# A change to a kernel

A Trainium2 kernel in raw Bass. Each change is traced through the code before it is run; then its result is given, and at the end why.

## The inputs

From the reference program:

~~~python
D_MODEL = 1024
BATCH = 1
SEQ = 256
DEPTH = 1
MEM_LEN = 256
MEM_HEADS = 4
MEM_HEAD_DIM = D_MODEL // MEM_HEADS
A_HEADS = 8
A_HEAD_DIM = 64
A_WIDTH = A_HEADS * A_HEAD_DIM
MOBA_BLOCK = 256
MOBA_TOPK = 3
B_HEADS = 4
B_QK_DIM = 64
B_V_DIM = 2 * B_QK_DIM
B_QK_WIDTH = B_HEADS * 2 * B_QK_DIM
B_WIDTH = B_HEADS * B_V_DIM
MIX_WIDTH = A_WIDTH + B_WIDTH
IN_WIDTH = 3 * A_WIDTH + 2 * B_QK_WIDTH + B_WIDTH
IN_SPLITS = [A_WIDTH, 2 * A_WIDTH, 3 * A_WIDTH, 3 * A_WIDTH + B_QK_WIDTH, 3 * A_WIDTH + 2 * B_QK_WIDTH]
N_ATT_HEADS = A_HEADS + B_HEADS
REL_BUCKETS = 32
REL_MAX_DIST = 128
D_FF = -(-8 * D_MODEL // (3 * 256)) * 256
Q_BLOCK = 128
EPS = 1e-6
NEG_INF = -1e30
DEPTH_2 = 2
N_A = DEPTH_2 // 2
N_B = DEPTH_2 - N_A
N_MEM = 256
HEAD_DIM = 64
RWKV_HEADS = 12
RWKV_DIM = RWKV_HEADS * HEAD_DIM
MEM_DIM = MEM_HEADS * HEAD_DIM
MIX_WIDTH_2 = RWKV_DIM + MEM_DIM
DECAY_LORA = 64
AAA_LORA = 64
MV_LORA = 32
GATE_LORA = 128
A_IN = RWKV_IN + MEM_DIM
MLA_HEADS = 12
def setup_inputs(seed=0):
    out = dict(first_inputs(seed))
    for name, value in second_inputs(seed + 1).items():
        if name != "x":
            out[name + "_2"] = value
    return out
def setup_inputs(seed=0):
    import zlib
    import numpy as np
    out = dict(_drawn_inputs(seed))
    spreads = {}
    factors = {'moba_out_g': 3.377,
     'diff_subln_g': 3.821,
     'cross_norm_g': 8.0,
     'mem_norm_g': 8.0,
     'ffn_norm_g': 3.448,
     'mem_norm_g_2': 8.0,
     'a_norm1_g_2': 2.951,
     'a_aaa_bias_2': 3.092,
     'a_lnx_g_2': 6.161,
     'a_lnx_b_2': 4.619,
     'a_norm2_g_2': 3.496,
     'kv_norm_g_2': 8.0,
     'kv_latent_g_2': 8.0,
     'b_norm1_g_2': 8.0,
     'b_q_norm_g_2': 8.0,
     'b_norm2_g_2': 4.796,
     'final_norm_g_2': 2.857}
    for name, (base, spread) in spreads.items():
        noise = np.random.default_rng([zlib.crc32(name.encode()), seed]).standard_normal(out[name].shape)
        drawn = base * np.exp(spread * noise) if base else spread * noise
        out[name] = __import__('jax').numpy.asarray(drawn.astype(out[name].dtype))
    for name, factor in factors.items():
        out[name] = (out[name] * factor).astype(out[name].dtype)
    return out
~~~

## The kernel

This version passes the check below. Parts that the changes do not touch are left out, as marked.

~~~python
import math
import numpy as np
import concourse.bass as bass
from concourse import mybir
F32 = mybir.dt.float32
F32R = mybir.dt.float32r
I32 = mybir.dt.int32
ACT = mybir.ActivationFunctionType
ALU = mybir.AluOpType
AX = mybir.AxisListType
P = 128
S = 256
NT = S // P
D = 1024
KT = D // P
FF = 2816
NPAIR = FF // 256
KB = 1024
NEG = -1e30
HUGE = 3e38
EPS = 1e-6
LNX_EPS = 64e-5
RING = 4
UNIT = 2048
# ... lines 25 to 30 left out
LEVELS = 5
# ... lines 32 to 36 left out
class Signal:
    def __init__(self, nc, name, step=1, **stages):
        self.sem, self.step = nc.alloc_semaphore(name), step
        self.first, self.count, at = {}, stages, 0
        for stage, n in stages.items():
            self.first[stage] = at
            at += n
    def at(self, stage, n):
        assert 0 <= n < self.count[stage], (stage, n)
        return self.sem, self.step * (self.first[stage] + n + 1)
    def all(self, stage):
        return self.at(stage, self.count[stage] - 1)
# ... lines 49 to 51 left out
    def at(self, chain, n):
        return self.chains[chain].at("all", n)
    def all(self, chain):
        return self.chains[chain].all("all")
    def of(self, chain):
        return self.chains[chain].sem
class Steps:
    def __init__(self, nc, engine, name):
        self.engine, self.sem, self.n = engine, nc.alloc_semaphore(name), 0
    def mark(self, instruction):
        instruction.then_inc(self.sem, 1)
        self.n += 1
        return self.n
    def so_far(self):
        return self.sem, self.n
JOBS = {}
# ... lines 68 to 90 left out
JOBS["kvu0"] = ("kv_w_up_2", 2, 0, 1024, (0, 1, 2, 3))
JOBS["kvu1"] = ("kv_w_up_2", 2, 1024, 512, (0, 1))
for _g, _w in ((0, 512), (1, 512), (2, 128)):
    JOBS[f"bq{_g}"] = ("b_q_up_2", 4, 512 * _g, _w, (0, 1))
for _g in range(2):
# ... lines 96 to 102 stand in the diff
    units, of = [], {}
    for name, job in JOBS.items():
        of[name] = []
# ... lines 106 to 119 left out
        w, nk, c0, width, _ = job
# ... lines 121 to 128 left out
GAINS = {n: (i, name, w) for i, (n, name, w) in enumerate((
    ("lambda", "diff_lambda", 256), ("moba", "moba_out_g", 512), ("sub", "diff_subln_g", P), ("lat", "kv_latent_g_2", 256),
    ("q", "b_q_norm_g_2", 512)))}
# ... lines 132 to 138 stand in the diff
    return channels.rearrange("p k (u t) -> p k u t", t=P)
def backwards(channels):
    return by_tile(channels)[:, :, :, ::-1]
LATENT_TURNS = [("k", 0, 2), ("k", 1, 7), ("k", 2, 2), ("k", 3, 4), ("k", 4, 2), ("k", 5, 5), ("q", 0, 4), ("q", 1, 2), ("q", 2, 5),
# ... lines 143 to 148 left out
class Kernel:
    def __init__(self, nc, t, out_dram, total_units):
        self.nc, self.t, self.out_dram = nc, t, out_dram
        self.units, self.of = schedule()
# ... lines 153 to 155 left out
    def signals(self):
# ... lines 157 to 161 left out
        self.loaded = [nc.alloc_semaphore(f"weights_loaded_{s}") for s in range(RING)]
        self.first_loaded = nc.alloc_semaphore("first_half_loaded")
        self.first_hi = nc.alloc_semaphore("first_half_hi")
        self.first_lo = nc.alloc_semaphore("first_half_lo")
        self.hi_done = nc.alloc_semaphore("weights_hi")
        self.lo_done = nc.alloc_semaphore("weights_lo")
        self.used = nc.alloc_semaphore("weights_used")
        self.io_x = nc.alloc_semaphore("x_loaded")
        self.io_mem = [nc.alloc_semaphore(f"mem_loaded_{n}") for n in range(2)]
        self.io_vectors = nc.alloc_semaphore("vectors_loaded")
        self.io_mix = nc.alloc_semaphore("first_gain_loaded")
        self.io_gain_rows = nc.alloc_semaphore("gain_rows_loaded")
        self.io_table = nc.alloc_semaphore("bias_table_loaded")
        self.io_lines = nc.alloc_semaphore("bias_lines_written")
        self.io_bias = {tag: nc.alloc_semaphore(f"bias_loaded_{tag}") for tag in ("a", "b")}
        self.io_const = nc.alloc_semaphore("constants_loaded")
        self.io_lora = nc.alloc_semaphore("lora_loaded")
        self.io_out = nc.alloc_semaphore("output_stored")
        self.io_gain = [nc.alloc_semaphore(f"gain_loaded_{b}") for b in range(2)]
        self.dve = Steps(nc, nc.vector, "dve_steps")
# ... lines 182 to 206 stand in the diff
        self.ch_hi = Signal(nc, "channels_hi", **turns)
        self.ch_lo = Signal(nc, "channels_lo", **turns)
        self.x_gained = Signal(nc, "channels_gained", mix=4, mem=4, mem2=4)
        self.x_kept = Signal(nc, "residual_kept", mix=4)
        rows = [n for n, j in JOBS.items() if len(j) == 5 and n not in RESIDUAL and n not in BY_CHANNELS and n[:3] != "ain"]
        self.tok0 = Signal(nc, "first_token_tile", **{n: 1 for n in rows})
# ... lines 213 to 220 stand in the diff
        self.raw_made = Signal(nc, "raw_channels", ain=11)
        each = {f"ff{n}": NPAIR for n in range(3)}
        self.gate_made = Signal(nc, "gates_made", **each)
        self.gate_scaled = Signal(nc, "gates_scaled", **each)
        self.up_scaled = Signal(nc, "values_scaled", **each)
        self.silu = Signal(nc, "silu", **each)
        self.hidden = Signal(nc, "hidden", **each)
        self.hid_hi = Signal(nc, "hidden_hi", **each)
        self.hid_lo = Signal(nc, "hidden_lo", **each)
# ... lines 230 to 247 left out
    def rw_signals(self):
# ... lines 249 to 259 left out
        both = 2 * LEVELS
# ... lines 261 to 289 left out
    def sb(self, name, shape, dtype=F32):
        return self.nc.alloc_sbuf_tensor(name, shape, dtype)
    def work(self, name, kb, shape, dtype=F32):
        size = 4 * int(np.prod(shape[1:]))
        assert kb * KB + size <= self.arena_size, (name, kb * KB + size, self.arena_size)
        return self.nc.alloc_sbuf_tensor_at(name, shape, dtype, offset=int(self.arena + kb * KB))
    def memory(self):
# ... lines 297 to 302 left out
        self.x, self.xn = self.sb("x", [P, KT, S]), self.sb("xn", [P, NT, D])
        at = nc.sbuf_base + (-nc.sbuf_base) % 64
# ... lines 305 to 311 left out
        self.gcols, self.gn1 = self.sb("gain_columns", [P, KT * len(CHANNEL_GAINS)]), self.sb("gain_columns_n1", [P, KT])
        self.R = self.sb("inverse_rms_rows", [P, 2, S])
        self.ones, self.mean_col = self.sb("ones", [P, P]), self.sb("mean_column", [P, 2])
        self.ch_ms, self.ch_rstd = self.sb("channel_mean_squares", [P, 8, 4]), self.sb("channel_inverse_rms", [P, 8, 4])
        self.ident, self.minus_half = self.sb("ident", [P, P]), self.sb("minus_half", [P, 16])
# ... lines 317 to 322 stand in the diff
        self.same_head, self.centring = self.sb("same_head", [P, P]), self.sb("centring", [P, P])
        self.lnx_eps, self.unit = self.sb("lnx_eps", [P, 1]), self.sb("unit", [P, C])
        self.omk, self.omm = self.sb("one_less_k_a", [P, RWB]), self.sb("one_less_mu", [P, SHB])
        self.middle = self.sb("middle_of_decays", [P, 2])
# ... lines 327 to 331 left out
        work = self.work
# ... lines 333 to 336 left out
        self.bank = [nc.alloc_psum_tensor(f"bank{b}", [P, 512], F32)[:, :] for b in range(8)]
# ... lines 338 to 352 left out
        self.OC = {n: (work(f"{n}_channels_hi", kb, [P, KT, S], F32R), work(f"{n}_channels_lo", kb + 8, [P, KT, S], F32R))
                   for n, kb in (("mixed", 64), ("bmix", 33))}
# ... lines 355 to 361 stand in the diff
        self.cross_kT = work("cross_kT", 8, [P, KT, S])
# ... lines 363 to 365 left out
        self.mk_rows = [work(f"mem_k_rows_{n}", 64 + 2 * n, [P, NT, S]) for n in range(2)]
# ... lines 367 to 373 stand in the diff
        self.sh, self.qmT = work("shifted", 48, [P, SHB, S]), work("memory_queries", 94, [P, 2, S])
        self.kk, self.lr = work("removal_key", 68, [P, RWB, S]), work("learning_rate", 74, [P, RWB, S])
# ... lines 376 to 405 left out
    def job_rows(self, name, tok):
        _, _, c0, width, _ = JOBS[name]
# ... lines 408 to 425 left out
    def turned_blocks(self, stage, n):
        m = TURNS[stage][n][2]
        blocks = self.bank[self.turn_bank(stage, n)][:, 0:m * P].rearrange("p (k t) -> p k t", k=m)
        return blocks[:, :, ::-1] if stage == "mixed" and n < 2 else blocks
    def gain_cols(self, name, b=None):
        c0 = CHANNEL_GAINS[name][0]
        return self.gcols[:, c0:c0 + KT] if b is None else self.gcols[:, c0 + b:c0 + b + 1]
# ... lines 433 to 438 left out
    def rstd_cols(self, stage):
        if stage in ROW_NORMS:
            return self.row_rstd[:, ROW_NORMS.index(stage), :]
        return self.ch_rstd[:, CH_NORMS.index(stage), 0:2]
# ... lines 443 to 454 left out
    def in_turn(self, tag, i):
        n, step, _ = ATTENTIONS[tag]
# ... lines 457 to 481 left out
        at, w = {"a": (0, 64), "b": (512, P), "c": (0, 256), "l": (0, 64)}.get(tag, (RW, 64))
# ... lines 483 to 485 left out
    def exps(self, tag, j):
        n, step, _, _, total, _ = self.attention(tag)
# ... lines 488 to 499 left out
    def latent_heads(self, n):
        which, pair, _ = LATENT_TURNS[n]
        return (self.k96 if which == "k" else self.q96)[:, 2 * pair:2 * pair + 2, :]
    def scale_of(self, tag):
        return {"c": 0.0625, "l": float(QK) ** -0.5}.get(tag, 0.125)
    def col(self, name, b):
# ... lines 506 to 512 stand in the diff
    COL_OF[_n] = ROWS_LOADED
# ... lines 514 to 542 left out
def tensor_program(k):
    nc, PE, bank, ident = k.nc, k.nc.tensor, k.bank, k.ident[:, :]
    def matmul(out, lhs, rhs, start, stop):
        return nc.tensor.matmul(out, lhs, rhs, start=start, stop=stop)
    def warm(n, b):
        for _ in range(n):
            nc.tensor.transpose(bank[b][:, 0:P], ident, ident)
    def turns(stage, groups, *after):
        for sem, value in after:
# ... lines 552 to 561 left out
        if (stage, n, low) not in known:
# ... lines 563 to 565 left out
        if (stage, part, kk, low) not in known:
            known.add((stage, part, kk, low))
            PE.wait_ge(*(k.x_lo if low else k.x_hi).at(stage, KT * part + kk))
    PASSES = ((0, k.w_hi), (0, k.w_lo), (1, k.w_hi))
    def product(name, i, x, turned=None, split=None):
        u, k0, n = k.of[name][i]
        _, _, _, _, _, width, pitch = k.units[u]
        banks, first, final = JOBS[name][4], i == 0, i == len(k.of[name]) - 1
        s, segs = u % RING, [(c, min(512, width - c)) for c in range(0, width, 512)]
        PE.wait_ge(k.hi_done, u + 1)
        for tok in range(NT):
# ... lines 577 to 591 left out
    def first_pass(n, kks, p_, x, start=False, final=False):
        low, w = PASSES[p_]
# ... lines 594 to 616 left out
        first_pass(1, range(4), 1, x, final=True).then_inc(k.used, 1)
# ... lines 618 to 620 left out
    def channel_block(out, u, cols, k0, n, pitch, x, start, stop, turned=None, split=None):
        s = u % RING
        for p_, (low, w) in enumerate(PASSES):
# ... lines 624 to 634 left out
        _, _, _, _, _, width, pitch = k.units[u]
        first, final, tiles = i == 0, i == len(k.of[name]) - 1, width // P
# ... lines 637 to 649 left out
    def mean_squares(stage):
        PE.wait_ge(*k.sums.all(stage))
        for j in range(2 if stage == "n1" else 1):
            for tok in range(NT):
                c = 2 * j + tok
                m = matmul(bank[7][:, c:c + 1], k.R[:, j, tok * P:(tok + 1) * P], k.mean_col[:, 0:1], True, True)
        m.then_inc(k.ms.sem, 1)
# ... lines 657 to 670 left out
    def heads_turned(stage, blocks, banks=(4, 5, 6, 7), freed=()):
# ... lines 672 to 807 left out
        for tok in range(NT):
# ... lines 809 to 852 left out
    def feed_forward(n):
        name, stage = f"ff{n}", f"ffn{n}"
        def gates_and_values(pair, i):
            u, k0, nk = k.of[name][2 * pair + i]
            par = pair % 2
            PE.wait_ge(k.lo_done, u + 1)
            for j in range(2):
                for c in range(2):
                    m = channel_block(bank[2 * par + j][:, c * S:(c + 1) * S], u, 256 * j + P * c, k0, nk, 512, X,
                                      i == 0 and c == 0, i == c == 1, split=(stage, 0))
                if i == 1 and j == 0:
                    m.then_inc(k.gate_made.sem, 1)
# ... lines 865 to 872 stand in the diff
                for p_ in (0, 2, 1):
                    low, w = PASSES[p_]
                    if p_:
                        PE.wait_ge(*(k.hid_lo.at(name, pair) if low else (k.lo_done, u + 1)))
# ... lines 877 to 880 left out
                m.then_inc(k.used, 1)
                return
            PE.wait_ge(k.lo_done, u + 1)
            PE.wait_ge(*k.hid_hi.at(name, pair))
            for m_ in range(KT):
                for p_, (low, w) in enumerate(PASSES):
                    if m_ == 0 and low:
                        PE.wait_ge(*k.hid_lo.at(name, pair))
# ... lines 889 to 895 left out
        for pair in range(NPAIR):
# ... lines 897 to 912 left out
    def way_part(name, i, tiles, kks, start, final=False, ready=None):
        u, k0, _ = k.of[name][i]
# ... lines 915 to 954 left out
        which, pair, b = LATENT_TURNS[n]
        for sem, value in freed:
            PE.wait_ge(sem, value)
        rows = k.kcat if which == "k" else k.qr
        for j, (h, tok) in enumerate((h, tok) for h in (2 * pair, 2 * pair + 1) for tok in range(NT)):
# ... lines 960 to 986 left out
    def way_out(kk, blocks, first=False, final=False):
        i, at = divmod(kk, 4)
# ... lines 989 to 1012 left out
    def latent_attention():
        _, _, spans, off, total, _ = k.attention("l")
# ... lines 1015 to 1047 left out
        way_out(3, range(4)).then_inc(k.used, 1)
        latent_pair(5)
        way_out(4, range(4))
        way_out(5, range(4), final=True).then_inc(k.used, 1)
    latent_attention()
# ... lines 1053 to 1082 stand in the diff
    def decays_and_rates(m_):
        for b in range(2 * m_, 2 * m_ + 2) if m_ < 3 else ():
            if b == 0:
                PE.wait_ge(k.io_lora, 64)
                PE.wait_ge(*k.r_kept.all("n1"))
                PE.wait_ge(*k.shifted.at("sh", SHIFTED.index(18)))
# ... lines 1089 to 1288 left out
def vector_program(k):
    nc, V, bank = k.nc, k.nc.vector, k.bank
# ... lines 1291 to 1299 left out
        s, cols = u % RING, slice(n * UNIT // 4, (n + 1) * UNIT // 4)
        assert split["n"] == u
        V.wait_ge(k.hi_done, u + 1)
        low = V.tensor_tensor(k.w_lo[:, s, cols], k.w_raw[:, s, cols], k.w_hi[:, s, cols].bitcast(F32), ALU.subtract)
# ... lines 1304 to 1310 left out
        for tok in range(NT):
# ... lines 1312 to 1316 left out
        hi, low = k.turn_target(stage)
# ... lines 1318 to 1323 left out
        tok, k0, m = TURNS[stage][n]
# ... lines 1325 to 1328 left out
    def gained_lo(stage, n, rows):
        hi, low = k.turn_target(stage)
        tok, k0, m = TURNS[stage][n]
        cols = (slice(None), slice(k0, k0 + m), slice(tok * P, (tok + 1) * P))
# ... lines 1333 to 1345 left out
    def rows_of(name):
        _, _, _, width, banks = JOBS[name]
# ... lines 1348 to 1351 left out
        for c in range(0, width, 512):
            w = min(512, width - c)
            rows, made = k.job_rows(name, 0)[:, c:c + w], bank[banks[c // 512]][:, 0:w]
# ... lines 1355 to 1358 left out
    def heads_kept(name):
        for n in range(2) if name[:2] == "in" else (1,):
            V.wait_ge(*((k.used, k.of[name][-1][0] + 1) if n else k.blocks.at(name, 0)))
            made = k.product_bank(name, n).rearrange("p (k t) -> p k t", k=2)
            if name[:2] == "in":
                V.wait_ge(*k.r_kept.all("mix"))
                heads, R = k.job_heads(name, n), k.R[:, 0:1, :].to_broadcast((P, 2, S))
                if int(name[2]) % 3 == 0:
                    heads, made, R = backwards(heads), by_tile(made), by_tile(R)
                V.tensor_tensor(heads, made, R, ALU.mult).then_inc(k.kept_v.sem, 1)
            else:
                V.tensor_copy(k.job_heads(name, n), made).then_inc(k.kept_v.sem, 1)
# ... lines 1371 to 1373 left out
    def split_lo(stage, part, b):
        hi, low = k.split_target(stage, part)
        V.wait_ge(*k.x_hi.at(stage, KT * part + b))
        V.scalar_tensor_tensor(out=low[:, b, :], in0=k.x[:, b, :], scalar=k.split_gain(stage, part, b), in1=hi[:, b, :].bitcast(F32),
                               op0=ALU.mult, op1=ALU.subtract).then_inc(k.x_lo.sem, 1)
    def add(name, made, n, b, ending):
        V.wait_ge(*((k.used, ending + 1) if n == made - 1 else k.blocks.at(name, n)))
        V.tensor_tensor(k.x[:, b:b + 2, :], k.product_bank(name, n).rearrange("p (k t) -> p k t", k=2), k.x[:, b:b + 2, :],
                        ALU.add).then_inc(k.added.sem, 1)
    def residual(name, b0=0):
        stage = RESIDUAL[name]
# ... lines 1385 to 1400 stand in the diff
        residual(name, b0)
    def sum_blocks(stage, j=0):
        sq = k.sq[stage + "_2" * j]
        V.wait_ge(*k.ch_squares.at(stage, 9 if j else 1))
        k.dve.mark(V.tensor_tensor(sq[:, 0:4, :], sq[:, 0:4, :], sq[:, 4:8, :], ALU.add))
        V.wait_ge(*k.dve.so_far())
        k.dve.mark(V.tensor_tensor(sq[:, 0:2, :], sq[:, 0:2, :], sq[:, 2:4, :], ALU.add))
        V.wait_ge(*k.dve.so_far())
        V.tensor_tensor(k.R[:, j, :], sq[:, 0, :], sq[:, 1, :], ALU.add).then_inc(k.sums.sem, 1)
# ... lines 1410 to 1416 stand in the diff
    def attention(tag, between=None, finish=None):
# ... lines 1418 to 1421 left out
        def inverse(i):
# ... lines 1423 to 1432 left out
            V.wait_ge(*k.dve.so_far())
# ... lines 1434 to 1445 left out
        def maxima(heads):
            for h in heads:
                V.wait_ge(*k.qk.at(tag, h))
                b, scale = bank[4 + h % 2], k.scale_of(tag)
                if h >= 4 and step == 1:
                    V.wait_ge(*k.o.at(tag, h - 4))
                if bias:
# ... lines 1453 to 1458 left out
                    for tok in range(NT):
                        cols = slice(off[tok], off[tok] + spans[tok])
                        r = V.tensor_tensor_reduce(out=k.lbuf[:, h % 2, cols], in0=b[:, cols], in1=k.head_bias(tag, h)[:, cols],
                                                   scale=-scale, scalar=HUGE, op0=ALU.add, op1=ALU.min,
                                                   accum_out=stat(h)[:, tok:tok + 1])
# ... lines 1464 to 1530 left out
    V.tensor_reduce(out=k.lamb[:, 0:2], in_=k.lprod[:, :, :], axis=AX.X, op=ALU.add).then_inc(k.dve_once.sem, 1)
# ... lines 1532 to 1549 left out
            V.tensor_tensor(k.gn1[:, :], k.gain_cols("n1"), k.gain_cols("final"), ALU.mult).then_inc(k.dve_once.sem, 1)
# ... lines 1551 to 1572 left out
        for tok in range(NT):
# ... lines 1574 to 1592 left out
        for tok in range(NT):
            V.wait_ge(*k.rows_a.at(name, tok))
            V.tensor_scalar(k.mem_v[n][:, tok, :], bank[tok][:, 256:512], k.rstd_cols("mem2")[:, tok:tok + 1], None,
                            ALU.mult).then_inc(k.rows_v.sem, 1)
# ... lines 1597 to 1600 left out
        for tok in range(NT):
# ... lines 1602 to 1605 left out
        V.tensor_tensor(stat[:, 0:2], stat[:, 0:2], k.rstd_cols("cross"), ALU.mult).then_inc(k.maxed.sem, 1)
    def cross_exps_normed(h):
# ... lines 1608 to 1611 left out
        for tok in range(NT):
            cols = slice(tok * S, (tok + 1) * S)
# ... lines 1614 to 1618 left out
        high, low = k.OC["oc"]
# ... lines 1620 to 1640 left out
    def feed_forward(n):
        name, stage = f"ff{n}", f"ffn{n}"
        R = k.R[:, 0:1, :].to_broadcast((P, 2, S))
        def pairs(b):
            return bank[b][:, :].rearrange("p (k t) -> p k t", k=2)
        for pair in range(NPAIR):
# ... lines 1647 to 1654 left out
            else:
                V.wait_ge(*k.hid_lo.at(name, pair - 1))
            V.tensor_tensor(k.gates[:, par, :, :], pairs(2 * par), R, ALU.mult).then_inc(k.gate_scaled.sem, 1)
            V.wait_ge(k.used, u + 2)
            V.tensor_tensor(k.values[:, par, :, :], pairs(2 * par + 1), R, ALU.mult).then_inc(k.up_scaled.sem, 1)
# ... lines 1660 to 1662 left out
            V.wait_ge(*k.up_scaled.at(name, pair))
            V.tensor_tensor(k.values[:, par, :, :], k.gates[:, par, :, :], k.values[:, par, :, :], ALU.mult).then_inc(k.hidden.sem, 1)
            V.wait_ge(*k.hid_hi.at(name, pair))
# ... lines 1666 to 1672 stand in the diff
    product("ain0", 0)
    mean_squares("n1")
# ... lines 1675 to 1677 left out
    V.wait_ge(*k.r_kept.all("n1"))
    recurrence_vector(k, attention, product, low_part, split)
    for b in range(KT):
        V.scalar_tensor_tensor(out=k.x[:, b, :], in0=k.x[:, b, :], scalar=k.gain_cols("final", b), in1=k.R[:, 0, :], op0=ALU.mult,
                               op1=ALU.mult).then_inc(k.x1.sem, 1)
# ... lines 1683 to 1685 left out
    V.wait_ge(*k.dve.so_far())
# ... lines 1687 to 1689 left out
    V.wait_ge(*k.dve.so_far())
# ... lines 1691 to 1696 left out
        k.dve.mark(V.scalar_tensor_tensor(out=red, in0=around, scalar=-part, in1=src, op0=ALU.mult, op1=ALU.add))
# ... lines 1698 to 1726 left out
    def rotate(src, heads, stage, part=0):
        for tok in range(NT):
# ... lines 1729 to 1740 left out
    last = ["kvu1", "bq0", "bq1", "bq2"]
# ... lines 1742 to 1764 left out
    def latent_attention():
        _, _, spans, off, total, _ = k.attention("l")
        high, low = k.OC["bmix"]
        def stat(j):
            return k.stats[:, j % 4, :]
        for i in range(MLA_HEADS + 4):
            if i < MLA_HEADS:
# ... lines 1772 to 1776 left out
                for tok in range(NT):
                    cols = slice(off[tok], off[tok] + spans[tok])
                    r = V.tensor_tensor_reduce(out=k.lbuf[:, i % 2, cols], in0=bank[4 + i % 2][:, cols], in1=k.causal[:, cols],
                                               scale=-k.scale_of("l"), scalar=HUGE, op0=ALU.add, op1=ALU.min,
                                               accum_out=stat(i)[:, tok:tok + 1])
# ... lines 1782 to 1784 left out
            if 1 <= i <= MLA_HEADS:
# ... lines 1786 to 1790 left out
                for tok in range(NT):
                    cols = slice(off[tok], off[tok] + spans[tok])
# ... lines 1793 to 1802 left out
            if 6 <= i < 14:
                low_part(k.of["bout1"][(i - 6) // 4][0], (i - 6) % 4)
    latent_attention()
    residual_job("bout0", 0)
# ... lines 1807 to 1818 stand in the diff
    name = f"ain{g}"
    return (k.used, k.of[name][-1][0] + 1) if g == 4 or n == 1 else k.blocks.at(name, 0)
def recurrence_vector(k, attention, product, low_part, split):
    nc, V, bank, sh = k.nc, k.nc.vector, k.bank, k.sh
    rB, kB = sh[:, 0:RWB, :], sh[:, RWB:2 * RWB, :]
    kk, lr, cs, ar = k.kk, k.lr, k.cs, k.ar
    R = k.R[:, 1:2, :].to_broadcast((P, 2, S))
    def raw_pair(g, n):
        made = bank[JOBS[f"ain{g}"][4][n]][:, :].rearrange("p (k t) -> p k t", k=2)
        b = AIN_PAIRS[g][n][0]
        V.wait_ge(*made_by(k, g, n))
        if b >= SHB:
            V.tensor_tensor(k.qmT[:, :, :], made, R, ALU.mult).then_inc(k.raw_made.sem, 1)
            return
        at = SHIFTED.index(b)
        if at >= 4:
            V.wait_ge(*k.shifted.at("sh", at - 3))
        V.tensor_tensor(k.raw[at // 2 % 2], made, R, ALU.mult).then_inc(k.raw_made.sem, 1)
# ... lines 1837 to 1862 left out
        V.tensor_tensor_scan(out=cs[:, b, :, :].rearrange("p c t -> p (c t)"), data0=k.reset[:, :, :].rearrange("p c t -> p (c t)"),
                             data1=k.sig[:, b, :, :].rearrange("p c t -> p (c t)"), initial=0.0, op0=ALU.mult,
                             op1=ALU.add).then_inc(k.dve_once.sem, 1)
# ... lines 1866 to 1876 left out
        V.scalar_tensor_tensor(out=kk[:, b, :], in0=kB[:, b, :], scalar=k.col("a_k_k_2", b),
                               in1=bank[4 + b // 2][:, b % 2 * S:(b % 2 + 1) * S], op0=ALU.mult, op1=ALU.mult).then_inc(k.dve_once.sem, 1)
# ... lines 1879 to 1904 left out
        k.dve.mark(V.scalar_tensor_tensor(out=removals(half), in0=of_chunks(kk, half), scalar=-1.0, in1=decays(k.down, half, 0),
                                          op0=ALU.mult, op1=ALU.mult))
# ... lines 1907 to 1956 left out
    for half in range(2):
# ... lines 1958 to 2031 left out
    V, made = k.nc.vector, k.bank[5][made_side(n, 1), 0:RWB * C].rearrange("p (b v) -> p b v", b=RWB)
# ... lines 2033 to 2040 left out
def scalar_program(k):
    nc, A, bank = k.nc, k.nc.scalar, k.bank
# ... lines 2043 to 2053 left out
        s, cols = u % RING, slice(n * UNIT // 4, (n + 1) * UNIT // 4)
# ... lines 2055 to 2110 left out
    def residual(name, b0=0):
        stage = RESIDUAL[name]
        for b in range(b0, KT if len(JOBS[name]) == 2 else b0 + 4):
            A.wait_ge(*k.added.at(stage, b // 2))
            split_hi(stage, 0, b)
            if b % 4 == 3 and (name, b) != ("ff1", 7):
                A.activation(k.sq[stage][:, b - 3:b + 1, :], k.x[:, b - 3:b + 1, :], ACT.Square).then_inc(k.ch_squares.sem, 1)
# ... lines 2118 to 2399 left out
    def latent_attention():
        _, _, spans, off, total, _ = k.attention("l")
        for i in range(MLA_HEADS + 3):
            if i < MLA_HEADS:
# ... lines 2404 to 2406 left out
                for tok in range(NT):
                    cols = slice(off[tok], off[tok] + spans[tok])
                    e = A.activation(k.exps("l", i)[:, cols], k.lbuf[:, i % 2, cols], ACT.Exp, bias=k.stats[:, i % 4, tok:tok + 1],
                                     scale=-1.0, accum_out=k.stats[:, i % 4, 2 + tok:3 + tok])
# ... lines 2411 to 2415 left out
            if 2 <= i < MLA_HEADS + 2:
# ... lines 2417 to 2421 left out
                A.activation(k.ptbuf[:, at:at + total], bank[6 + j % 2][:, 0:total], ACT.Copy).then_inc(k.pt.sem, 1)
            if (i >= 4 and i % 2 == 0) or i == MLA_HEADS + 2:
                n = i // 2 - 2
                A.wait_ge(*k.pair_made.at("l", n))
                A.activation(k.OC["bmix"][0][:, n, :], bank[2 + n % 2][:, 0:S], ACT.Copy).then_inc(k.pair_hi.sem, 1)
            if 2 <= i < 10:
                high_part(k.of["bout1"][(i - 2) // 4][0], (i - 2) % 4)
    latent_attention()
# ... lines 2430 to 2445 stand in the diff
        A.wait_ge(*k.raw_made.at("ain", raw_of(g, n)))
        for b in AIN_PAIRS[g][n]:
            at = SHIFTED.index(b)
            A.activation(sh[:, b, :], k.raw[at // 2 % 2][:, at % 2, :], ACT.Copy, scale=k.omm[:, b:b + 1]).then_inc(k.kept.sem, 1)
    A.wait_ge(*k.pool_once.all("less"))
    keep_pair(0, 0)
    A.wait_ge(*k.shifted.at("sh", SHIFTED.index(18)))
    A.activation(sh[0:64, 18, :], sh[0:64, 18, :], ACT.Tanh).then_inc(k.act_once.sem, 1)
    A.wait_ge(*k.shifted.at("sh", SHIFTED.index(19)))
# ... lines 2455 to 2559 left out
def gpsimd_program(k):
# ... lines 2561 to 2580 left out
    def channel_norm(stage):
        ms, rstd = k.ch_ms[:, CH_NORMS.index(stage), :], k.ch_rstd[:, CH_NORMS.index(stage), :]
        G.wait_ge(*k.ms_kept.all(stage))
        if stage == "cross":
            k.pool.mark(G.tensor_scalar(rstd[:, 0:2], ms[:, 0:2], EPS, k.scale_of("c") ** -2, ALU.add, ALU.mult))
        else:
            k.pool.mark(G.tensor_scalar(rstd[:, 0:2], ms[:, 0:2], EPS, None, ALU.add))
        G.wait_ge(*k.pool.so_far())
        G.tensor_tensor(rstd[:, 0:2], rstd[:, 0:2], k.minus_half[:, 0:2], ALU.pow).then_inc(k.rstd_done.sem, 1)
        if stage in ("ffn0", "ffn1", "ffn2"):
            G.wait_ge(*k.rstd_done.all(stage))
            diagonals(stage, 0, rstd[:, 0:2])
# ... lines 2593 to 2671 left out
    G.wait_ge(*k.pool.so_far())
# ... lines 2673 to 2679 left out
    for c0, w, base in ((0, P, 0), (P, S, P)):
        G.wait_ge(*k.pool.so_far())
# ... lines 2682 to 2688 left out
    G.wait_ge(*k.dve_once.all("k_turned"))
    for tok in range(NT):
# ... lines 2691 to 2697 stand in the diff
    nc.sync.dma_start(k.w_raw[:, 0, 0:1024], k.t["weights"][0][:, 0:1024]).then_inc(k.first_loaded, 16)
    nc.sync.dma_start(k.w_raw[:, 0, 1024:UNIT], k.t["weights"][0][:, 1024:UNIT]).then_inc(k.loaded[0], 16)
    for u in range(1, k.total_units):
# ... lines 2701 to 2710 stand in the diff
    k = Kernel(nc, t, out_dram, total_units)
    tensor_program(k)
# ... lines 2713 to 2742 left out
def constants():
    half = 16
# ... lines 2745 to 2749 left out
def place_unit(unit, spec, arrays):
    if spec[0] == "pair":
        _, names, pair, k0 = spec
# ... lines 2753 to 2760 left out
    _, name, k0, nk, c0, width, pitch = spec
# ... lines 2762 to 2792 left out
~~~

## The check

Each version is built for the chip and then run in the instruction-level simulator with its race detector on. The run must end, and the outputs must be finite and agree with the reference within bounds. A version can fail by a data race, a semaphore race, a deadlock, NaN or inf, wrong values, a read of memory that it has not written, or a refusal by the build. The simulator fills memory that was never written with NaN and refuses most reads of bytes that still belong to an earlier tile.

## Change 1, to the kernel above

~~~diff
--- before.py
+++ after.py
@@ -96,7 +96,7 @@
     JOBS[f"bout{_g}"] = ("b_w_out_2", KT, 512 * _g, 512, (2 * _g, 2 * _g + 1))
 JOBS["ff2"] = (("b_ffn_gu_2",), "b_ffn_down_2")
 RESIDUAL = {"out0": "cross", "out1": "cross", "co0": "ffn0", "co1": "ffn0", "aout0": "ffn1", "aout1": "ffn1",
-            "bout0": "ffn2", "bout1": "ffn2", "ff0": "n1", "ff1": "kvb", "ff2": "last"}
+            "bout0": "ffn2", "bout1": "ffn2", "ff0": "n1", "ff1": "kvb"}
 BY_CHANNELS = ("in0", "in1", "in3", "in4", "ck0", "ck1", "cq0", "cq1")
 SOURCE = {"out": "mixed", "co": "oc", "aout": "amix", "bout": "bmix"}
 def schedule():
@@ -132,7 +132,7 @@
 CHANNEL_GAINS = {n: (KT * i, name) for i, (n, name) in enumerate((
     ("mix", "mix_norm_g"), ("cross", "cross_norm_g"), ("ffn0", "ffn_norm_g"), ("final", "final_norm_g"), ("n1", "a_norm1_g_2"),
     ("ffn1", "a_norm2_g_2"), ("kv", "kv_norm_g_2"), ("b1", "b_norm1_g_2"), ("ffn2", "b_norm2_g_2"),
-    ("last", "final_norm_g_2"), ("mem", "mem_norm_g"), ("mem2", "mem_norm_g_2")))}
+    ("mem", "mem_norm_g"), ("mem2", "mem_norm_g_2")))}
 ATTENTIONS = {"a": (8, 1, True), "b": (4, 2, True), "c": (4, 1, False), "m0": (4, 1, False), "m1": (4, 1, False),
               "l": (12, 1, True)}
 def by_tile(channels):
@@ -182,25 +182,27 @@
         self.act = Steps(nc, nc.scalar, "act_steps")
         self.pool = Steps(nc, nc.gpsimd, "pool_steps")
         norms = dict(mix=2, mem=2, moba=2, sub=8, mem2=2, cross=1, ffn0=1, n1=1, ffn1=1, kvb=1, lat=2, qlat=2, ffn2=1,
-                     last=1)
+                     last=2)
         self.squares = Signal(nc, "squares_summed", mix=2, mem=2, moba=2, sub=8, mem2=2, lat=2, qlat=2)
         self.rstd_done = Signal(nc, "inverse_rms", **norms)
         self.normed = Signal(nc, "rows_normed", moba=2, sub=8, lat=2, qlat=2)
         stages = list(SPLITS)
-        self.added = Signal(nc, "residual_added", **{n: KT // 2 for n in stages + ["last"]})
+        self.added = Signal(nc, "residual_added", **{n: KT // 2 for n in stages})
         self.x_hi = Signal(nc, "residual_hi", **{n: KT * m for n, m in SPLITS.items()})
         self.x_lo = Signal(nc, "residual_lo", **{n: KT * m for n, m in SPLITS.items()})
-        self.ch_squares = Signal(nc, "residual_squares", cross=2, ffn0=2, n1=10, ffn1=2, kvb=2, ffn2=2, last=4)
-        self.sums = Signal(nc, "squares_of_blocks_summed", cross=1, ffn0=1, n1=2, ffn1=1, kvb=1, ffn2=1, last=1)
-        self.ms = Signal(nc, "mean_squares", **{n: 1 for n in stages + ["last"]})
-        self.ms_kept = Signal(nc, "mean_squares_kept", **{n: 1 for n in stages + ["last"]})
+        self.ch_squares = Signal(nc, "residual_squares", cross=2, ffn0=2, n1=10, ffn1=2, kvb=2, ffn2=2)
+        self.sums = Signal(nc, "squares_of_blocks_summed", cross=1, ffn0=1, n1=2, ffn1=1, kvb=1, ffn2=1)
+        self.ms = Signal(nc, "mean_squares", **{n: 1 for n in stages})
+        self.ms_kept = Signal(nc, "mean_squares_kept", **{n: 1 for n in stages})
         wide = dict(mix=1, ffn0=1, n1=2, ffn1=1, ffn2=1)
         self.diag = Signal(nc, "inverse_rms_diagonal", **wide)
         self.r_made = Signal(nc, "inverse_rms_broadcast", mix=1, ffn0=1, n1=1, ffn1=1, ffn2=1)
         self.r_kept = Signal(nc, "inverse_rms_broadcast_kept", mix=1, ffn0=1, n1=1, ffn1=1, ffn2=1)
         self.x1 = Signal(nc, "second_residual", n1=KT)
-        self.last_gained = Signal(nc, "output_gained", last=KT)
-        self.last_turned = Signal(nc, "output_turned", last=2)
+        self.io_last = nc.alloc_semaphore("output_gain_loaded")
+        self.last_made = Signal(nc, "output_rows_made", last=4)
+        self.last_squares = Signal(nc, "output_squares_summed", last=4)
+        self.last_gained = Signal(nc, "output_rows_gained", last=4)
         self.last_rows_v = Signal(nc, "output_rows_by_dve", last=2)
         self.last_rows_a = Signal(nc, "output_rows_by_act", last=2)
         self.turned = Signal(nc, "blocks_turned", **turns)
@@ -213,8 +215,8 @@
         plain = {n: (2 if JOBS[n][3] > 512 or n[:4] == "kv_m" else 1) for n in rows}
         self.rows_v = Signal(nc, "rows_by_dve", **plain)
         self.rows_a = Signal(nc, "rows_by_act", **plain)
-        self.blocks = Signal(nc, "channel_blocks_made", **{n: (3 if n[:2] == "ff" else 0 if n == "ain4" else 1)
-                                                           for n in JOBS if n in RESIDUAL or n in BY_CHANNELS or n[:3] == "ain"})
+        self.blocks = Signal(nc, "channel_blocks_made", **{n: (0 if n in ("ff2", "ain4") else 3 if n[:2] == "ff" else 1)
+                                                           for n in JOBS if n in RESIDUAL or n == "ff2" or n in BY_CHANNELS or n[:3] == "ain"})
         self.kept_v = Signal(nc, "heads_kept_by_dve", **{n: 2 if n[:2] == "in" else 1 for n in BY_CHANNELS})
         self.kept_a = Signal(nc, "heads_kept_by_act", **{n: 1 for n in BY_CHANNELS if n[:2] != "in"})
         self.mem_normed = Signal(nc, "memory_rows_normed", mem=2)
@@ -317,6 +319,7 @@
         self.cols = self.sb("cols", [P, 64])
         self.row_rstd = self.sb("row_inverse_rms", [P, 8, 2])
         self.rstd2 = self.sb("rstd2", [P, 16])
+        self.last_ms = self.sb("output_mean_squares", [P, 4])
         self.stats, self.lamb = self.sb("stats", [P, 4, 8]), self.sb("lambda_", [P, 8])
         self.masks = self.sb("chunk_masks", [P, 8, C], mybir.dt.bfloat16)
         self.head_of = self.sb("head_of", [P, RWB, RW_HEADS])
@@ -355,7 +358,7 @@
         self.OC["oc"] = (work("oc_channels_hi", 40, [P, KT, S], F32R), work("oc_channels_lo", 72, [P, KT, S], F32R))
         self.OC["amix"] = (work("amix_channels_hi", 36, [P, KT, S], F32R), work("amix_channels_lo", 60, [P, KT, S], F32R))
         self.sq = {n: work(f"squares_{n}", kb, [P, KT, S]) for n, kb in (
-            ("cross", 0), ("ffn0", 24), ("n1", 8), ("n1_2", 16), ("ffn1", 8), ("kvb", 24), ("ffn2", 24), ("last", 24))}
+            ("cross", 0), ("ffn0", 24), ("n1", 8), ("n1_2", 16), ("ffn1", 8), ("kvb", 24), ("ffn2", 24))}
         self.mem1_squares = work("mem1_squares", 24, [P, NT, D])
         self.cross_v, self.mem_squares = work("cross_v", 16, [P, NT, D]), work("mem_squares", 0, [P, NT, D])
         self.mem2, self.mem2_squares = work("mem2_rows", 56, [P, NT, D]), work("mem2_squares", 44, [P, NT, D])
@@ -367,7 +370,7 @@
         self.HH = work("hidden_hi", 46, [P, 2, 2, S], F32R)
         self.HL = work("hidden_lo", 50, [P, 2, 2, S], F32R)
         self.gates, self.values = work("gates", 54, [P, 2, 2, S]), work("values", 58, [P, 2, 2, S])
-        self.xg = work("output_gained", 8, [P, KT, S])
+        self.last_gain, self.last_sq = work("output_gain", 8, [P, D]), work("output_squares", 24, [P, 512])
         self.decay_up, self.aaa_up = work("decay_up", 80, [64, RW]), work("aaa_up", 80, [P, RW])
         self.gate_up, self.head_of_t = work("gate_up", 83, [P, RW]), work("head_of_t", 87, [RW_HEADS, RW])
         self.raw = [g[:, 0:2 * S].rearrange("p (k t) -> p k t", k=2) for g in self.gains]
@@ -506,7 +509,7 @@
         return self.cols[:, COL_OF[name] + b:COL_OF[name] + b + 1]
 Y_BANK, VARIANCE_BANK = (7, 7, 7, 6), (7, 7, 2, 3)
 ROW_NORMS = ("mix", "mem", "moba", "mem2", "lat", "qlat")
-CH_NORMS = ("cross", "ffn0", "n1", "ffn1", "kvb", "ffn2", "last")
+CH_NORMS = ("cross", "ffn0", "n1", "ffn1", "kvb", "ffn2")
 COL_OF, ROWS_LOADED = {}, 0
 for _n, _w in (("a_shift_mu_2", SHB * P), ("a_decay_bias_2", RW), ("a_aaa_bias_2", RW), ("a_k_k_2", RW), ("a_k_a_2", RW),
                ("a_r_k_2", RW), ("a_lnx_g_2", RW), ("a_lnx_b_2", RW)):
@@ -865,8 +868,33 @@
                     if pair == 0:
                         mean_squares(stage)
             m.then_inc(k.used, 1)
+        def rows_back(pair):
+            u, _, nk = k.of[name + "d"][pair]
+            if pair == 0:
+                for tok in range(NT):
+                    for b in range(KT):
+                        matmul(bank[4 + 2 * tok + b // 4][:, b % 4 * P:(b % 4 + 1) * P], k.x[:, b, tok * P:(tok + 1) * P], ident,
+                               b % 4 == 0, False)
+            PE.wait_ge(k.lo_done, u + 1)
+            PE.wait_ge(*k.hid_hi.at(name, pair))
+            for tok in range(NT):
+                for half in range(2):
+                    for p_, (low, w) in enumerate(PASSES):
+                        if low and tok == half == 0:
+                            PE.wait_ge(*k.hid_lo.at(name, pair))
+                        for kk in range(nk):
+                            m = matmul(bank[4 + 2 * tok + half][:, :], (k.HH, k.HL)[low][:, pair % 2, kk, tok * P:(tok + 1) * P],
+                                       w[:, u % RING, kk * D + 512 * half:kk * D + 512 * half + 512], False,
+                                       pair == NPAIR - 1 and p_ == 2 and kk == nk - 1)
+                    if pair == NPAIR - 1:
+                        m.then_inc(k.last_made.sem, 1)
+            if pair < NPAIR - 1:
+                m.then_inc(k.used, 1)
         def way_back(pair):
             u, _, nk = k.of[name + "d"][pair]
+            if n == 2:
+                rows_back(pair)
+                return
             if pair == 0:
                 PE.wait_ge(k.hi_done, u + 1)
                 PE.wait_ge(*k.hid_hi.at(name, pair))
@@ -1053,30 +1081,6 @@
     PE.wait_ge(*k.maxed.all("l"))
     channel_job("bout1", k.OC["bmix"])
     feed_forward(2)
-    PE.wait_ge(*k.up_scaled.all("ff2"))
-    PE.wait_ge(*k.added.at("last", 0))
-    def turned_back(blocks):
-        for b in blocks:
-            PE.wait_ge(*k.last_gained.at("last", b))
-            for tok in range(NT):
-                m = nc.tensor.transpose(bank[2 * tok + b // 4][:, b % 4 * P:(b % 4 + 1) * P], k.xg[:, b, tok * P:(tok + 1) * P], ident)
-            if b % 4 == 3:
-                m.then_inc(k.last_turned.sem, 1)
-    def squares_of(b, first, final):
-        for tok in range(NT):
-            m = matmul(bank[4][:, tok:tok + 1], k.sq["last"][:, b, tok * P:(tok + 1) * P], k.mean_col[:, 0:1], first and tok == 0,
-                       final and tok == 1)
-        return m
-    PE.wait_ge(*k.sums.all("last"))
-    squares_of(0, True, False)
-    squares_of(1, False, False)
-    PE.wait_ge(*k.ch_squares.at("last", 2))
-    squares_of(4, False, False)
-    squares_of(5, False, False)
-    PE.wait_ge(*k.ch_squares.at("last", 3))
-    squares_of(6, False, False)
-    squares_of(7, False, True).then_inc(k.ms.sem, 1)
-    turned_back(range(KT))
 def recurrence_tensor(k, matmul, heads_turned, attention, way_part, projection):
     nc, PE, bank, ident = k.nc, k.nc.tensor, k.bank, k.ident[:, :]
     sh, ar, bk = k.sh, k.ar, k.bk
@@ -1385,16 +1389,11 @@
         made, ending = (4, k.of[name + "d"][-1][0]) if len(JOBS[name]) == 2 else (2, k.of[name][-1][0])
         for n in range(made):
             add(name, made, n, b0 + 2 * n, ending)
-            if stage == "last" and n == 2:
-                V.wait_ge(*k.ch_squares.at("last", 1))
-                V.tensor_tensor(k.sq["last"][:, 0:2, :], k.sq["last"][:, 0:2, :], k.sq["last"][:, 2:4, :],
-                                ALU.add).then_inc(k.sums.sem, 1)
-            if n and stage != "last":
+            if n:
                 split_lo(stage, 0, b0 + 2 * n - 2)
                 split_lo(stage, 0, b0 + 2 * n - 1)
-        if stage != "last":
-            split_lo(stage, 0, b0 + 2 * made - 2)
-            split_lo(stage, 0, b0 + 2 * made - 1)
+        split_lo(stage, 0, b0 + 2 * made - 2)
+        split_lo(stage, 0, b0 + 2 * made - 1)
     def residual_job(name, b0):
         for i in range(len(k.of[name])):
             product(name, i)
@@ -1410,7 +1409,7 @@
     def mean_squares(stage):
         n = 4 if stage == "n1" else 2
         V.wait_ge(*k.ms.all(stage))
-        V.tensor_copy(k.ch_ms[:, CH_NORMS.index(stage), 0:n], bank[4 if stage == "last" else 7][:, 0:n]).then_inc(k.ms_kept.sem, 1)
+        V.tensor_copy(k.ch_ms[:, CH_NORMS.index(stage), 0:n], bank[7][:, 0:n]).then_inc(k.ms_kept.sem, 1)
     def heads_copied(stage, n, dst, rows=P):
         V.wait_ge(*k.ht_turned.at(stage, n))
         V.tensor_copy(dst, bank[k.heads_bank(stage, n)][0:rows, :].rearrange("p (k t) -> p k t", k=2)).then_inc(k.ht_v.sem, 1)
@@ -1666,7 +1665,8 @@
             V.tensor_tensor(k.HL[:, par, :, :], k.values[:, par, :, :], k.HH[:, par, :, :].bitcast(F32),
                             ALU.subtract).then_inc(k.hid_lo.sem, 1)
         lo(k.of[name + "d"][-1][0] + AHEAD)
-        residual(name)
+        if name in RESIDUAL:
+            residual(name)
     feed_forward(0)
     sum_blocks("n1")
     sum_blocks("n1", 1)
@@ -1807,12 +1807,23 @@
     residual_job("bout1", 4)
     sum_blocks("ffn2")
     feed_forward(2)
-    mean_squares("last")
-    V.wait_ge(*k.rstd_done.all("last"))
-    for half in range(2):
-        V.wait_ge(*k.last_turned.at("last", half))
-        V.tensor_scalar(k.xn[:, 0, 512 * half:512 * half + 512], bank[half][:, :], k.rstd_cols("last")[:, 0:1], None,
-                        ALU.mult).then_inc(k.last_rows_v.sem, 1)
+    def output_gained(n):
+        tok, cols = n // 2, slice(n % 2 * 512, n % 2 * 512 + 512)
+        V.wait_ge(*k.last_made.at("last", n))
+        if n == 0:
+            V.wait_ge(k.io_last, 16)
+        V.tensor_tensor(k.xn[:, tok, cols], bank[4 + n][:, :], k.last_gain[:, cols], ALU.mult).then_inc(k.last_gained.sem, 1)
+    def output_rows(tok):
+        rows = k.xn[:, tok, 0:512]
+        V.wait_ge(*k.last_gained.at("last", 2 * tok))
+        V.wait_ge(*k.rstd_done.at("last", tok))
+        V.tensor_scalar(rows, rows, k.last_ms[:, 2 * tok + 1:2 * tok + 2], None, ALU.mult).then_inc(k.last_rows_v.sem, 1)
+    output_gained(0)
+    output_gained(1)
+    output_gained(2)
+    output_rows(0)
+    output_gained(3)
+    output_rows(1)
 def raw_of(g, n):
     return sum(len(pairs) for pairs in AIN_PAIRS[:g]) + n
 def made_by(k, g, n):
@@ -2430,16 +2441,23 @@
     residual_job("bout0", 0)
     residual_job("bout1", 4)
     feed_forward(2)
-    for b in range(KT):
-        A.wait_ge(*k.added.at("last", b // 2))
-        if b % 2 == 0:
-            A.activation(k.sq["last"][:, b:b + 2, :], k.x[:, b:b + 2, :], ACT.Square).then_inc(k.ch_squares.sem, 1)
-        A.activation(k.xg[:, b, :], k.x[:, b, :], ACT.Copy, scale=k.gain_cols("last", b)).then_inc(k.last_gained.sem, 1)
-    A.wait_ge(*k.rstd_done.all("last"))
-    for half in range(2):
-        A.wait_ge(*k.last_turned.at("last", half))
-        A.activation(k.xn[:, 1, 512 * half:512 * half + 512], bank[2 + half][:, :], ACT.Copy,
-                     scale=k.rstd_cols("last")[:, 1:2]).then_inc(k.last_rows_a.sem, 1)
+    def output_squares(n):
+        A.wait_ge(*k.last_made.at("last", n))
+        if n:
+            A.wait_ge(*k.last_squares.at("last", n - 1))
+        A.activation(k.last_sq[:, :], bank[4 + n][:, :], ACT.Square, scale=float(D) ** -0.5,
+                     accum_out=k.last_ms[:, n:n + 1]).then_inc(k.last_squares.sem, 1)
+    def output_rows(tok):
+        rows = k.xn[:, tok, 512:D]
+        A.wait_ge(*k.last_gained.at("last", 2 * tok + 1))
+        A.wait_ge(*k.rstd_done.at("last", tok))
+        A.activation(rows, rows, ACT.Copy, scale=k.last_ms[:, 2 * tok + 1:2 * tok + 2]).then_inc(k.last_rows_a.sem, 1)
+    output_squares(0)
+    output_squares(1)
+    output_squares(2)
+    output_rows(0)
+    output_squares(3)
+    output_rows(1)
 def recurrence_scalar(k, attention, product, hi, split):
     A, bank, sh = k.nc.scalar, k.bank, k.sh
     def keep_pair(g, n):
@@ -2691,7 +2709,13 @@
         G.tensor_copy(k.kcat[:, tok, :].rearrange("p (h d) -> p h d", d=QK)[:, :, 64:96],
                       k.ckr[:, tok, 256:288].unsqueeze(1).to_broadcast((P, MLA_HEADS, 32))).then_inc(k.pool_once.sem, 1)
     channel_norm("ffn2")
-    channel_norm("last")
+    nc.gpsimd.dma_start(k.last_gain[:, :], t["final_norm_g_2"].to_broadcast((P, D))).then_inc(k.io_last, 16)
+    for tok in range(NT):
+        first, both = (k.last_ms[:, 2 * tok + i:2 * tok + i + 1] for i in range(2))
+        G.wait_ge(*k.last_squares.at("last", 2 * tok + 1))
+        k.pool.mark(G.tensor_scalar(both, both, first, EPS, ALU.add, ALU.add))
+        G.wait_ge(*k.pool.so_far())
+        G.tensor_tensor(both, both, k.minus_half[:, 0:1], ALU.pow).then_inc(k.rstd_done.sem, 1)
 def sync_program(k):
     nc, SP = k.nc, k.nc.sync
     nc.sync.dma_start(k.xn[:, :, :], k.t["x"].rearrange("(t p) d -> p t d", p=P)).then_inc(k.io_x, 16)
@@ -2701,10 +2725,10 @@
         if u >= RING:
             SP.wait_ge(k.used, u - RING + 1)
         nc.sync.dma_start(k.w_raw[:, u % RING, :], k.t["weights"][u]).then_inc(k.loaded[u % RING], 16)
-    for half in range(2):
-        cols = slice(512 * half, 512 * half + 512)
-        for tok, rows in enumerate((k.last_rows_v, k.last_rows_a)):
-            SP.wait_ge(*rows.at("last", half))
+    for tok in range(NT):
+        for half, rows in enumerate((k.last_rows_v, k.last_rows_a)):
+            cols = slice(512 * half, 512 * half + 512)
+            SP.wait_ge(*rows.at("last", tok))
             nc.sync.dma_start(k.out_dram[tok * P:(tok + 1) * P, cols], k.xn[:, tok, cols]).then_inc(k.io_out, 16)
     SP.wait_ge(k.io_out, 64)
 def build(nc, t, out_dram, total_units):
~~~

### Trace

1. The hunks, in order.
- `RESIDUAL` drops ff2; `CHANNEL_GAINS` drops "last", so the mem and mem2 columns shift by 8.
- Signals: `rstd_done` last=2; "last" leaves `added`, `ch_squares`, `sums`, `ms`, `ms_kept`; new `io_last`, and `last_made`, `last_squares` (4 each); `last_gained` goes from `KT` to 4.
- `blocks`: ff2 gets 0.
- New `last_ms` [P,4]; `sq["last"]` and `xg` go; `last_gain` [P,1024] at 8 KiB, `last_sq` [P,512] at 24 KiB; `CH_NORMS` drops "last".
- TensorE: `rows_back` accumulates x and the down product into banks 4 to 7; the old tail (transposes, `squares_of`) goes.
- VectorE: `residual` and `mean_squares` lose their "last" branches; ff2 skips `residual`; `output_gained` reads `bank[4 + n]`, writes `xn`; `output_rows` scales it.
- ScalarE: `output_squares` reads `bank[4 + n]`, accumulates into `last_ms`; `output_rows`.
- GpSimd: DMA into `last_gain`, inverse rms in `last_ms`.
- Sync: loop order of the four stores.

2. Bookkeeping. `Signal.first` is summed in stage order, and "last" is the final stage of `rstd_done`, so last=2 moves no earlier value. GpSimd increments it once per `tok`, twice. `blocks` with ff2=0 matches `rows_back`, which never increments it; `add` no longer runs for ff2. `gain_cols` takes `c0` from the dictionary, so the shift is followed by every printed reader; the loader of `gcols` is left out.

3. The seed in `rows_back`, pair 0. Output `bank[4 + 2*tok + b//4][:, b%4*128 : ...]`: tok 0, b 0 is bank 4 columns 0:128 with start; b 3 is bank 4 columns 384:512 without; b 4 is bank 5 with start; tok 1, b 7 is bank 7 columns 384:512. Does the start flag lose a partial sum? The Trainium skill, page "PSUM — Partial Sum Buffer", states that a first matmul clears the written-bits of its whole bank, and that later matmuls overwrite where the bit is clear. So b%4 = 0 clears, the other three overwrite and set their bits, and all 512 columns are set when the down matmuls add with start False. `x[:, b, tokens].T @ ident` puts tokens on partitions and channel 128b onward on columns, matching `512 * half` of the weights. The sum is x plus the product.

4. Are x and the banks ready for the seed? `gates_and_values(0)` passes `split=(stage, 0)`, and the printed split wait is `PE.wait_ge(*(k.x_lo if low else k.x_hi).at(stage, KT * part + kk))`; each of those follows `added`, so all eight blocks of x are final. Bank 7 also holds the mean squares: `mean_squares(stage)` writes `bank[7][:, c:c+1]` and VectorE copies it out, then `ms_kept`. The seed stands before the waits of `rows_back`. The body of the loop that calls `way_back` (in lines 897 to 912) is left out, so whether a wait there covers bank 7 cannot be settled.

5. The down matmuls. `HH[:, pair % 2, kk, tokens]` is [128,128] stationary, `w[:, u % RING, kk*1024 + 512*half : +512]` moving; kk 1, half 1 ends at 2048 = `UNIT`. Output is one bank of 512. `lo_done >= u+1` covers both weight halves, `hid_hi.at` comes first, `hid_lo.at` precedes the first low pass (tok 0, half 0, p_ 2). Pairs 0 to 9 increment `used`; pair 10 increments `last_made` four times, for banks 4, 5, 6, 7 in order (n = 2·tok + half). Pair 10 omits `used`; it is the final unit, and the Sync loop waits only up to `u - RING + 1`, so no printed wait needs it.

6. The readers of banks 4 to 7. VectorE: `V.wait_ge(*k.last_made.at("last", n))`, then `V.tensor_tensor(k.xn[:, tok, cols], bank[4 + n][:, :], k.last_gain[:, cols], ALU.mult)`. ScalarE: `A.wait_ge(*k.last_made.at("last", n))`, for n > 0 `last_squares.at("last", n - 1)`, then `A.activation(k.last_sq[:, :], bank[4 + n][:, :], ACT.Square, ...)`. Does anything order the two reads of one bank?
- n = 0: VectorE waits `last_made` 1 and `io_last` 16; ScalarE waits `last_made` 1. Neither waits for the other; both read bank 4, 128 partitions, 512 columns.
- n = 1: both released by `last_made` 2; ScalarE's extra wait is on its own semaphore. Bank 5, unordered.
- n = 2: the same on bank 6.
- n = 3: VectorE has passed `rstd_done.at("last", 0)`, which follows `last_squares` 2 (banks 4, 5 only). ScalarE has passed `last_gained` 2 (banks 4, 5 only). Bank 7 stays unordered.
VectorE never waits on `last_squares`, and ScalarE waits on `last_gained` only after its own read of the same bank. The Trainium skill, on that PSUM page, states that two engines on one bank and quadrant at once raise a collision error, a ScalarE read with a VectorE read included, and that colliding readers get wrong data. The removed code kept them apart: VectorE on `bank[half]`, ScalarE on `bank[2 + half]`. All four banks now carry an unordered pair.

7. The load of `last_gain`. The `dma_start` into 8 to 12 KiB follows `channel_norm("ffn2")`, hence `ms_kept` of ffn2, which follows the whole latent attention. The old `xg` at the same offset was written only after ff2. The printed ff2 buffers lie at 46 to 62 KiB and `sq["ffn2"]` at 24 to 32 KiB, clear of it; some other tenants of 8 to 12 KiB are in lines left out. The read is covered by `V.wait_ge(k.io_last, 16)` at n = 0. The repeating source of this `dma_start`, a DRAM tensor, is legal.

8. `last_sq` and `last_ms`. `last_sq` (24 to 26 KiB) overlays `sq["ffn2"]`, last read by `sum_blocks("ffn2")`, long before `last_made`. Repeated writes are chained by `last_squares.at(n - 1)`. Column n gets Σ(v/32)² = Σv²/1024 over one half. For tok 0, GpSimd waits `last_squares` 2, forms column 1 + column 0 + EPS, waits its own mark, raises to −0.5; tok 1 waits 4 and uses columns 2, 3. Each column is written before it is read, and both `output_rows` read column 2·tok+1 behind `rstd_done.at("last", tok)`. The result is x·gain·rstd, as before.

9. Progress and stores. ScalarE's `output_rows(0)` needs `last_gained` 2, given by `output_gained(1)` with no dependence back. VectorE's `output_rows(0)` needs squares 0 and 1, issued before ScalarE's first `output_rows`. `rstd_done` for tok 1 needs `output_squares(3)`, which follows only `output_rows(0)`. No cycle forms. VectorE's in-place scaling waits `last_gained.at(2 * tok)`. Sync takes columns 0:512 on `last_rows_v.at(tok)` and 512:1024 on `last_rows_a.at(tok)`, matching the writers; four stores give 64.

10. Weighing. Counts, flags, values and progress close. Steps 4 and 7 rest partly on lines left out. The fault the printed lines show is step 6: ScalarE and VectorE read the same PSUM bank, released by the same increment, with no order on any schedule, first at bank 4. The forecast is a PSUM bank conflict reported as a data race.

Verdict before the run: it fails with a data race (chance of passing: 17 in 100).

### Result

The version failed with a data race.

~~~text
PsumBankConflict: PSUM bank conflict (core 0): DVE READ(bank4) and the earlier Activation READ(bank4) both use PSUM bank 4, partitions 0-31, and nothing orders them: the earlier instruction is Activation instruction #653 and engine DVE is only synchronized with Activation instructions through #652.
Prior Instruction I-13012 : ACT Activation wait:S[output_rows_made]>=1 out=[dt.float32@output_squares_111_set:[[512, 128], [1, 512]], dt.float32@output_mean_squares_set:[[4, 128], [1, 1]]] in=[dt.float32@bank4_set:[[512, 128], [1, 512]], 0, 0.03125, 0] func=ActivationFunctionType.Square  update:S[output_squares_summed]++1
Current Instruction I-11586 : DVE TensorTensor wait:S[output_gain_loaded]>=16 out=[dt.float32@xn_set:[[2048, 128], [1, 512]]] in=[dt.float32@bank4_set:[[512, 128], [1, 512]], dt.float32@output_gain_110_set:[[1024, 128], [1, 512]]] op=AluOpType.mult  update:S[output_rows_gained]++1
~~~

## Trying a fix

Step 6 found this fault: ACT #653 is `output_squares(0)`, reading bank4; the DVE TensorTensor is `output_gained(0)`, synchronized with Activation only through #652. A repair must order both readers on banks 4 to 7, so `output_gained` waits on `last_squares` at its own n.

~~~diff
--- before.py
+++ after.py
@@ -1811,4 +1811,5 @@
         tok, cols = n // 2, slice(n % 2 * 512, n % 2 * 512 + 512)
         V.wait_ge(*k.last_made.at("last", n))
+        V.wait_ge(*k.last_squares.at("last", n))
         if n == 0:
             V.wait_ge(k.io_last, 16)
~~~

Every VectorE read of `bank[4 + n]` now follows the ScalarE read that increments `last_squares` for n, on all four banks. ScalarE needs `last_gained` 2 only after squares 0 to 2, and those need nothing from VectorE, so no cycle forms. ScalarE's own chain orders the increments of `last_squares`. No count or buffer changes. The remaining risk is a fault hidden in the tail behind the first one: the stores, the inverse rms or values. Chance of passing: 90 in 100.

The patched version passed the check.

The run confirms that the patched version passes; it was not run on a chip. The patch cures the fault on banks 4 to 7 by making VectorE read each bank after ScalarE has read it; the two may still read different banks at once. The kept `last_made` wait is now redundant. The forecast's "those need nothing from VectorE" is false: `last_made` follows matmuls that wait for VectorE's `hid_lo`. Those increments precede `output_gained(0)` in VectorE's order, so no cycle forms.

## Why change 1 failed

The deciding rule comes from the Trainium skill, page "PSUM — Partial Sum Buffer": two engines must not use one bank and 32-partition quadrant at once, reads against reads included. Before the change, the output rows were read by VectorE from `bank[half]` and by ScalarE from `bank[2 + half]`, so those reads never met in one bank.

On a chip the kernel would be at fault too if the reads overlap (not run): that page reports a collision error and mostly wrong data for colliding readers.

The trace in hindsight. The forecast was right, by the real cause, and step 6 decided it. Banks 5 to 7 are not reported by the message; the patched version orders them by the same wait.

Steps 2, 4 and 7 rested on left-out lines: the loader of `gcols`, the reuse of bank 7 by the seed after the mean squares, and other tenants of 8 to 12 KiB under `last_gain`. The patched version differs from the failing one only in one added VectorE wait, so it keeps all three, and the simulator accepts them; on the chip they are not run. The trace named no second fault, and the run showed none.

To carry over. When a change lets two engines access one PSUM bank in the same 32-partition quadrant, such as a ScalarE square and a VectorE multiply, check that one access waits, directly or through another engine, on the other's completion. A shared wait on the producing matmul orders neither read against the other.
